# A change to a kernel

A Trainium2 kernel in Tile. Each change is traced through the code before it is run; then its result is given, and at the end why.

## The inputs

From the reference program:

~~~python
D_MODEL = 2048
BATCH = 1
SEQ = 256
DEPTH = 2
HEAD_DIM = 64
MIX_WIDTH = D_MODEL
A_WIDTH = MIX_WIDTH // 2
A_HEADS = A_WIDTH // HEAD_DIM
A_KV_HEADS = A_HEADS // 4
WINDOW = 128
B_WIDTH = MIX_WIDTH - A_WIDTH
POOL_WINDOWS = (2, 4, 8, 16)
POOL_GROUPS = len(POOL_WINDOWS)
POOL_GW = B_WIDTH // POOL_GROUPS
C_WIDTH = MIX_WIDTH // 2
C_HEADS = 4
C_DV = C_WIDTH // C_HEADS
C_DQK = C_DV // 2
C_CONV = 4
C_CHUNK = 64
FORGET_BIAS = 3.0
D_WIDTH = MIX_WIDTH - C_WIDTH
D_HEADS = D_WIDTH // HEAD_DIM
D_KV_HEADS = D_HEADS // 4
MOBA_BLOCK = 256
MOBA_TOPK = 3
MOBA_QCHUNK = 32
D_FF = 5632
FFN_CONV = 3
NORM_EPS = 1e-6
NEG_INF = -1e30
EVEN_IN = A_WIDTH + 2 * A_KV_HEADS * HEAD_DIM + B_WIDTH
ODD_IN = 2 * C_HEADS * C_DQK + 2 * C_WIDTH + 2 * C_HEADS + D_WIDTH + 2 * D_KV_HEADS * HEAD_DIM
N_EVEN = (DEPTH + 1) // 2
N_ODD = DEPTH // 2
kernel_name = 'hybrid_swa_pool_mlstm_moba_block'
_drawn_inputs = setup_inputs
def setup_inputs(seed: int = 0) -> dict:
    key = jax.random.key(seed)
    ks = jax.random.split(key, 25)
    D = D_MODEL
    def nrm(k, shape, s):
        return s * jax.random.normal(k, shape, jnp.float32)
    def gain(k, shape):
        return 1.0 + nrm(k, shape, 0.05)
    return {
        'x': nrm(ks[0], (BATCH, SEQ, D), 1.0),
        'c': nrm(ks[1], (BATCH, D), 1.0),
        'ada_w': nrm(ks[2], (DEPTH, D, 6 * D), D ** -0.5),
        'ada_b': nrm(ks[3], (DEPTH, 6 * D), 0.02),
        'norm_mix_pre': gain(ks[4], (DEPTH, D)),
        'norm_mix_post': gain(ks[5], (DEPTH, D)),
        'norm_ffn_pre': gain(ks[6], (DEPTH, D)),
        'norm_ffn_post': gain(ks[7], (DEPTH, D)),
        'ffn_w_up': nrm(ks[8], (DEPTH, D, 2 * D_FF), D ** -0.5),
        'ffn_conv_w': nrm(ks[9], (DEPTH, FFN_CONV, D_FF), FFN_CONV ** -0.5),
        'ffn_conv_b': nrm(ks[10], (DEPTH, D_FF), 0.02),
        'ffn_w_down': nrm(ks[11], (DEPTH, D_FF, D), D_FF ** -0.5),
        'ev_w_in': nrm(ks[12], (N_EVEN, D, EVEN_IN), D ** -0.5),
        'ev_w_out': nrm(ks[13], (N_EVEN, MIX_WIDTH, D), MIX_WIDTH ** -0.5),
        'ev_sinks': nrm(ks[14], (N_EVEN, A_HEADS), 1.0),
        'ev_pool_w': nrm(ks[15], (N_EVEN, POOL_GROUPS, POOL_GW, POOL_GW), POOL_GW ** -0.5),
        'ev_pool_b': nrm(ks[16], (N_EVEN, POOL_GROUPS, POOL_GW), 0.02),
        'ev_pool_scale': gain(ks[17], (N_EVEN, B_WIDTH)),
        'od_w_in': nrm(ks[18], (N_ODD, D, ODD_IN), D ** -0.5),
        'od_w_out': nrm(ks[19], (N_ODD, MIX_WIDTH, D), MIX_WIDTH ** -0.5),
        'od_conv_w': nrm(ks[20], (N_ODD, C_CONV, 2 * C_HEADS * C_DQK), C_CONV ** -0.5),
        'od_conv_b': nrm(ks[21], (N_ODD, 2 * C_HEADS * C_DQK), 0.02),
        'od_gate_b': jnp.concatenate([nrm(ks[22], (N_ODD, C_HEADS), 0.1),
                                      FORGET_BIAS + nrm(ks[23], (N_ODD, C_HEADS), 0.1)], axis=-1),
        'od_mh_norm': gain(ks[24], (N_ODD, C_WIDTH)),
    }
def setup_inputs(seed=0):
    import zlib
    import numpy as np
    out = dict(_drawn_inputs(seed))
    spreads = {}
    factors = {'ffn_conv_b': 6.084, 'ev_pool_b': 5.836, 'od_conv_b': 8.0, 'od_mh_norm': 13.896}
    for name, (base, spread) in spreads.items():
        noise = np.random.default_rng([zlib.crc32(name.encode()), seed]).standard_normal(out[name].shape)
        drawn = base * np.exp(spread * noise) if base else spread * noise
        out[name] = __import__('jax').numpy.asarray(drawn.astype(out[name].dtype))
    for name, factor in factors.items():
        out[name] = (out[name] * factor).astype(out[name].dtype)
    return out
~~~

## The kernel

This version passes the check below.

~~~python
from contextlib import ExitStack
import numpy as np
import concourse.bass as bass
import concourse.tile as tile
from concourse import mybir
from concourse._compat import with_exitstack
F32 = mybir.dt.float32
F32R = mybir.dt.float32r
AF = mybir.ActivationFunctionType
OP = mybir.AluOpType
AX = mybir.AxisListType
PSUM = bass.MemoryType.PSUM
D = 2048
T = 256
NK = D // 128
FF = 5632
NF = FF // 128
EPS = 1e-6
FAR = -2.6e32
FF_CHUNKS = ((0, 12), (12, 12), (24, 12), (36, 8))
SLOTS = (3, 2)
EARLY = (3, 5, 7, 9, 10)
ATAG = "aw"
GR = 37
N0 = 12
N1 = 24
ADA_0 = 48
ADA_FIRST = 1.0
PACE_0 = (2.7, 2.7, 1, 1, 0.5)
ADA_PACE = (0.8, 0.5, 0.3)
SH_M, SC_M, GT_M, SH_F, SC_F, GT_F = range(6)
PE_Q = 0
DVE_ADA = ([(0, s, b) for b in range(4 * PE_Q, NK) for s in (SC_F, SH_F)] + [(0, GT_F, b) for b in range(NK)]
           + [(1, s, b) for s in (SC_M, SH_M, GT_M, SC_F, SH_F, GT_F) for b in range(NK)])
PAIRS = [(8 * t + j, 8 * t + 4 + j) for t in range(2) for j in range(4)]
HEADS = np.array([64 * h + e for pr in PAIRS for h in pr for e in range(64)])
def cols(v):
    return v.reshape(-1, 128).T
def w_tiles(w):
    k, m = w.shape
    return w.reshape(k // 128, 128, m // 128, 128).transpose(2, 1, 0, 3)
def w_halves(w):
    k, m = w.shape
    return w.reshape(2, 8, 128, m // 256, 256).transpose(3, 0, 2, 1, 4).reshape(-1, 128, 8, 256)
def w_quarters(w):
    k, m = w.shape
    w = w.reshape(4, 4, 128, m // 512, 4, 128).transpose(0, 3, 2, 4, 1, 5)
    return w.reshape(4, m // 512, 128, 16, 128)
def w_moving(w):
    k, m = w.shape
    return w.reshape(k // 512, 4, 128, m // 512, 512).transpose(3, 0, 2, 1, 4)
def ada_quarters(sc, sh):
    w = np.stack([sc.reshape(D, 4, 4, 4, 32), sh.reshape(D, 4, 4, 4, 32)], axis=4)
    w = w.transpose(1, 0, 3, 4, 2, 5).reshape(4, 8, 2, 128, 1024)
    return w.transpose(0, 1, 3, 2, 4)
class Smalls:
    def __init__(self):
        self.at, self.n = {}, 0
    def add(self, name, n):
        self.at[name] = (self.n, n)
        self.n += n
SM = Smalls()
for l in range(2):
    SM.add(f"ada_b{l}", 96)
    for nm in ("norm_mix_pre", "norm_mix_post", "norm_ffn_pre", "norm_ffn_post"):
        SM.add(f"{nm}{l}", NK)
    SM.add(f"ffn_w{l}", 3 * NF)
    SM.add(f"ffn_b{l}", NF)
SM.add("pool_b", 8)
SM.add("pool_scale", 8)
SM.add("sinks", 16)
SM.add("od_w", 32)
SM.add("od_b", 8)
SM.add("mh", 8)
SM.add("gate_b", 2)
def lay_out(i):
    f = lambda n: np.asarray(i[n])
    a = {}
    a["x"] = f("x")[0]
    c = f("c")[0]
    a["c_col"] = cols(c)
    a["c_row"] = c[None]
    aw = f("ada_w")
    sec = lambda l, s: aw[l][:, s * D:(s + 1) * D]
    a["ada_m"] = ada_quarters(sec(0, SC_M), sec(0, SH_M))
    a["ada_f"] = ada_quarters(sec(0, SC_F), sec(0, SH_F))
    a["ada_g"] = sec(0, GT_M).reshape(D, NK, 4, 32).transpose(0, 2, 1, 3).reshape(NK, 128, D)
    a["ada_dve"] = np.stack([sec(l, s)[:, 128 * b:128 * b + 128].T for l, s, b in DVE_ADA])
    ev = f("ev_w_in")[0]
    a["ev_first"] = w_quarters(np.concatenate([ev[:, 1024:1280], ev[:, :1024][:, HEADS], ev[:, 1536:1792]], axis=1))
    a["ev_v"] = w_halves(ev[:, 1280:1536])
    a["ev_p"] = w_tiles(ev[:, 1792:])
    wo = f("ev_w_out")[0]
    a["ev_out"] = w_moving(np.concatenate([wo[:1024][HEADS], wo[1024:]]))
    a["pool_w"] = f("ev_pool_w")[0].reshape(4, 2, 128, 256).transpose(2, 0, 1, 3)
    od = f("od_w_in")[0]
    a["od_qk"] = w_tiles(od[:, :1024])
    a["od_v"] = w_halves(od[:, 1024:2048])
    a["od_o"] = w_tiles(od[:, 2048:3072])
    g = od[:, 3072:3080]
    z = np.zeros((D, 28), g.dtype)
    a["od_g"] = np.concatenate([g[:, :4], z, g[:, 4:]], axis=1).reshape(NK, 128, 36).transpose(1, 0, 2)
    q = od[:, 3080:4104][:, HEADS]
    a["od_first"] = w_quarters(np.concatenate([od[:, 4104:4360], q[:, :256]], axis=1))
    a["od_q"] = w_tiles(q[:, 256:])
    a["od_vd"] = w_halves(od[:, 4360:4616])
    wo = f("od_w_out")[0]
    a["od_out"] = w_moving(np.concatenate([wo[1024:][HEADS], wo[:1024]]))
    up, dn = f("ffn_w_up"), f("ffn_w_down")
    for l, n in ((0, N1), (1, 4)):
        pairs = up[l].reshape(D, 2, NF, 128)[:, ::-1, :n // 2].transpose(0, 2, 1, 3).reshape(D, 128 * n)
        a[f"up_first{l}"] = w_quarters(pairs)
    a["up"] = np.stack([w_tiles(up[l]) for l in range(2)])
    a["down"] = np.stack([w_moving(dn[l]) for l in range(2)])
    sm = np.zeros((128, SM.n), np.float32)
    def put(name, v):
        o, n = SM.at[name]
        sm[:, o:o + n] = v
    for l in range(2):
        put(f"ada_b{l}", cols(f("ada_b")[l]))
        for nm in ("norm_mix_pre", "norm_mix_post", "norm_ffn_pre", "norm_ffn_post"):
            put(f"{nm}{l}", cols(f(nm)[l]))
        put(f"ffn_w{l}", np.concatenate([cols(f("ffn_conv_w")[l][j]) for j in range(3)], axis=1))
        put(f"ffn_b{l}", cols(f("ffn_conv_b")[l]))
    put("pool_b", cols(f("ev_pool_b")[0].reshape(-1)))
    put("pool_scale", cols(f("ev_pool_scale")[0]))
    put("sinks", np.broadcast_to(f("ev_sinks")[0], (128, 16)))
    put("od_w", np.concatenate([cols(f("od_conv_w")[0][j]) for j in range(4)], axis=1))
    put("od_b", cols(f("od_conv_b")[0]))
    put("mh", cols(f("od_mh_norm")[0]))
    gb = np.zeros((128, 2), np.float32)
    gb[0:4, 0] = f("od_gate_b")[0][:4]
    gb[0:4, 1] = f("od_gate_b")[0][4:]
    put("gate_b", gb)
    a["smalls"] = sm
    return {k: np.ascontiguousarray(v) for k, v in a.items()}
@with_exitstack
def trunk(ctx: ExitStack, tc: tile.TileContext, A, out):
    nc = tc.nc
    const = ctx.enter_context(tc.tile_pool(name="const", bufs=1))
    wst = ctx.enter_context(tc.tile_pool(name="wst", bufs=4))
    whp = ctx.enter_context(tc.tile_pool(name="whp", bufs=6))
    wlp = ctx.enter_context(tc.tile_pool(name="wlp", bufs=5))
    gr = ctx.enter_context(tc.tile_pool(name="gr", bufs=GR))
    sml = ctx.enter_context(tc.tile_pool(name="sml", bufs=4))
    pp = ctx.enter_context(tc.tile_pool(name="pp", bufs=8, space=PSUM))
    ALL = slice(None)
    def granule(dt=F32, shape=(128, 2, T)):
        return gr.tile(list(shape), dt, name="g", tag="g")
    def half(name, dt=F32):
        return sml.tile([128, T], dt, name=name, tag="t", bufs=4)
    def bank(shape):
        return pp.tile(list(shape), F32, name="ps", tag="ps")
    smalls = const.tile([128, SM.n], F32, name="smalls")
    c_col = const.tile([128, NK], F32, name="c_col")
    c_rep = const.tile([128, NK, 32], F32, name="c_rep")
    c_row = const.tile([128, D], F32, name="c_row")
    X = [const.tile([128, D], F32, name=f"x{t}") for t in range(2)]
    nc.sync.dma_start(c_col, A["c_col"])
    nc.scalar.activation(c_col, c_col, AF.Silu)
    nc.vector.tensor_copy(c_rep, c_col[:, :, None].to_broadcast([128, NK, 32]))
    def x_part(t, c):
        return X[t][:, 512 * c:512 * c + 512]
    def sm(name, j=None, n=1):
        o, w = SM.at[name]
        return smalls[:, o:o + w] if j is None else smalls[:, o + j:o + j + n]
    ones = const.tile([128, 128], F32, name="ones")
    nc.vector.memset(ones, 1.0)
    ones_r = const.tile([128, 128], F32R, name="ones_r")
    nc.vector.tensor_copy(ones_r, ones)
    ident = const.tile([128, 128], F32, name="ident")
    nc.gpsimd.affine_select(ident, ones, pattern=[[-1, 128]], compare_op=OP.is_equal, fill=0.0,
                            base=0, channel_multiplier=1)
    eps = const.tile([128, 1], F32, name="eps")
    nc.vector.memset(eps, EPS)
    dist = const.tile([128, 384], F32, name="dist")
    def distances(windowed):
        for q0, cs in ((0, slice(0, 128)), (128, slice(128, 384))):
            n = cs.stop - cs.start
            d = dist[:, cs]
            nc.gpsimd.iota(d, pattern=[[1, n]], base=-q0, channel_multiplier=-1, allow_small_or_imprecise_dtypes=True)
            nc.gpsimd.affine_select(d, d, pattern=[[-1, n]], compare_op=OP.is_ge, fill=FAR,
                                    base=q0, channel_multiplier=1)
            if windowed and q0:
                nc.gpsimd.affine_select(d, d, pattern=[[1, n]], compare_op=OP.is_gt, fill=FAR,
                                        base=128 - q0, channel_multiplier=-1)
        return dist
    after = const.tile([128, T], F32, name="after")
    nc.gpsimd.memset(after, 0.0)
    nc.gpsimd.affine_select(after, after, pattern=[[1, T]], compare_op=OP.is_ge, fill=-1e32,
                            base=0, channel_multiplier=-1)
    class Behind:
        gen, pace, due, count, fillers = iter(()), 0.0, 0.0, 0, []
        marks, marked = (), 0
        def push(self):
            with ExitStack() as after_norm:
                if self.marked > 0:
                    self.marked -= 1
                    for ins in self.marks:
                        after_norm.enter_context(tc.issue_after(ins))
                next(self.gen, None)
            self.count += 1
        def step(self):
            self.due += self.pace
            while self.due >= 1:
                self.due -= 1
                self.push()
            for f in list(self.fillers):
                if next(f, 1) == 1:
                    self.fillers.remove(f)
        def fill(self, f):
            self.fillers.append(f)
            return f
        def drain(self, *fs):
            for f in fs:
                for _ in f:
                    pass
                if f in self.fillers:
                    self.fillers.remove(f)
        def finish(self):
            for _ in self.gen:
                pass
    behind = Behind()
    def load(src, shape=(128, NK, 128), tag="w"):
        w = wst.tile(list(shape), F32, name="w", tag=tag, bufs=SLOTS[tag == "a"])
        nc.sync.dma_start(w, src)
        return w
    def split(src, hi, lo):
        nc.scalar.activation(hi, src, AF.Copy)
        nc.vector.tensor_tensor(lo, src, hi.bitcast(F32), op=OP.subtract)
    def load_split(src, shape=(128, NK, 128)):
        w = load(src, shape)
        n = shape[1]
        parts = []
        for i in range(2):
            a, b = (n // 2) * i, n if i else n // 2
            hi = whp.tile([128, b - a, shape[2]], F32R, name="whi", tag="whi")
            lo = wlp.tile([128, b - a, shape[2]], F32R, name="wlo", tag="wlo")
            split(w[:, a:b, :], hi, lo)
            parts.append((hi, lo))
        behind.step()
        def at(i):
            hi, lo = parts[i // (n // 2) if i < n else 1]
            i %= n // 2
            return hi[:, i, :], lo[:, i, :]
        return at
    def mm3(ps, lhs, rhs, first, last, **kw):
        (lh, ll), (rh, rl) = lhs, rhs
        nc.tensor.matmul(ps, lh, rh, start=first, stop=False, **kw)
        nc.tensor.matmul(ps, lh, rl, start=False, stop=False, **kw)
        nc.tensor.matmul(ps, ll, rh, start=False, stop=last, **kw)
    def products(srcs, act, nk=NK):
        W = [load_split(s, (128, nk, 128)) for s in srcs]
        PS = [bank((128, T)) for _ in srcs]
        for k in range(nk):
            for w, ps in zip(W, PS):
                mm3(ps, w(k), act(k), k == 0, k == nk - 1)
        return PS
    def first_products(name, norm, between, pre=()):
        groups = A[name].shape[1]
        acc = [bank((128, 2, T)) for _ in range(2 * groups)]
        PS = [acc[m // 2][:, m % 2, :] for m in range(4 * groups)]
        for q in range(4):
            norm.scale(slice(4 * q, 4 * q + 4))
            for k in range(4 * q, 4 * q + 4):
                norm.tile(k)
            with ExitStack() as behind_norm:
                if q == 0:
                    for ins in norm.marks:
                        behind_norm.enter_context(tc.issue_after(ins))
                W = list(pre) if q == 0 else []
                W += [load_split(A[name][q, g]) for g in range(len(W), groups)]
                for g in range(groups):
                    for k in range(4):
                        for m in range(4):
                            mm3(PS[4 * g + m], W[g](4 * m + k), norm.tile(4 * q + k),
                                q + k == 0 and m % 2 == 0, q == 3 and k == 3, skip_group_check=True)
                        between(q, 4 * g + k)
        return PS
    def first_halves(name, norm, between, pre, done):
        groups = A[name].shape[1] // 2
        n = 4 * groups
        def banks():
            acc = [bank((128, 2, T)) for _ in range(n // 2)]
            return acc, [acc[m // 2][:, m % 2, :] for m in range(n)]
        def part(PS, g, q, last, W=None):
            W = W or load_split(A[name][q, g])
            for k in range(4):
                for m in range(4):
                    mm3(PS[4 * (g % groups) + m], W(4 * m + k), norm.tile(4 * q + k),
                        q + k == 0 and m % 2 == 0, k == 3 and q == last, skip_group_check=True)
        def quarter(q):
            norm.scale(slice(4 * q, 4 * q + 4))
            for k in range(4 * q, 4 * q + 4):
                norm.tile(k)
        acc, PS = banks()
        for q in range(2):
            quarter(q)
            with ExitStack() as behind_norm:
                if q == 0:
                    for ins in norm.marks:
                        behind_norm.enter_context(tc.issue_after(ins))
                for g in range(groups):
                    part(PS, g, q, 1, pre[g] if q == 0 and g < len(pre) else None)
                    between()
        held = []
        for a in acc:
            h = granule()
            nc.scalar.activation(h, a, AF.Copy)
            held += [h[:, 0, :], h[:, 1, :]]
        acc, PS = banks()
        for q in range(4):
            if q > 1:
                quarter(q)
            for g in range(groups):
                part(PS, groups + g, q, 3)
                between()
        out = {}
        for m in range(n):
            out[n + m] = PS[m]
        yield out
        for g in range(groups):
            acc = [bank((128, 2, T)) for _ in range(2)]
            PS = {4 * g + m: acc[m // 2][:, m % 2, :] for m in range(4)}
            W = [load_split(A[name][q, g]) for q in (2, 3)]
            for q in (2, 3):
                for k in range(4):
                    for m in range(4):
                        mm3(PS[4 * g + m], W[q - 2](4 * m + k), norm.tile(4 * q + k),
                            q + k == 2 and m % 2 == 0, q == 3 and k == 3, skip_group_check=True)
            for m in PS:
                nc.vector.tensor_tensor(held[m], PS[m], held[m], op=OP.add)
            yield {m: held[m] for m in PS}
    def product(src, act):
        return products([src], act)[0]
    def drain(g):
        for _ in g:
            pass
    def tok(a, t):
        return tuple(p[:, 128 * t:128 * t + 128] for p in a)
    def product_tok(srcs, act, dst):
        ps = [bank((128, 256)) for _ in range(2)]
        for h, src in enumerate(srcs):
            w = load_split(src, (128, 8, 256))
            for k in range(8):
                for t in range(2):
                    mm3(ps[t], tok(act(8 * h + k), t), w(k), h + k == 0, h == 1 and k == 7)
        for t in range(2):
            nc.scalar.activation(dst[:, t, :], ps[t], AF.Copy)
    mod = {(l, s): const.tile([128, NK], F32, name=f"mod{l}{s}") for l in range(2) for s in range(6)}
    ada_b = lambda l, s: sm(f"ada_b{l}", s * NK, NK)
    def ada_pair(name, q, sc, sh):
        ps = bank((128, 8, 32))
        for k2 in range(8):
            w = load(A[name][q, k2], (128, 2, 1024), ATAG[k2 % 2] if sc == SC_M else "a")
            for r in range(2):
                k = 2 * k2 + r
                for j in range(4):
                    nc.tensor.matmul(ps[32 * j:32 * j + 32], c_rep[:, k, :], w[:, r, 256 * j:256 * j + 256],
                                     start=k == 0, stop=k == NK - 1, tile_position=(0, 32 * j))
            if k2 < 7:
                yield
        tr = sml.tile([128, 8, 32], F32, name="tr", tag="t", bufs=4)
        nc.vector.transpose(tr.rearrange("p a b -> p (a b)"), ps.rearrange("p a b -> p (a b)"))
        c = slice(4 * q, 4 * q + 4)
        for s, a in ((sc, 0), (sh, 4)):
            nc.vector.tensor_tensor(mod[0, s][:, c], tr[:, a:a + 4, 0], ada_b(0, s)[:, c], op=OP.add)
        yield
    def ada_gate():
        ps = bank((128, 512))
        for k in range(NK):
            w = load(A["ada_g"][k], (128, 1, D), "a")
            for j in range(4):
                nc.tensor.matmul(ps[32 * j:32 * j + 32, :], c_rep[:, k, :], w[:, 0, 512 * j:512 * j + 512],
                                 start=k == 0, stop=k == NK - 1, tile_position=(0, 32 * j))
            if k < NK - 1:
                yield
        for i in range(2):
            c = slice(8 * i, 8 * i + 8)
            tr = sml.tile([128, 8, 32], F32, name="tr", tag="t", bufs=4)
            nc.vector.transpose(tr.rearrange("p a b -> p (a b)"), ps[:, 256 * i:256 * i + 256])
            nc.vector.tensor_tensor(mod[0, GT_M][:, c], tr[:, :, 0], ada_b(0, GT_M)[:, c], op=OP.add)
        yield
    def ada_rows(n0, n1):
        for n in range(n0, n1):
            l, s, b = DVE_ADA[n]
            m = mod[l, s][:, b:b + 1]
            w = load(A["ada_dve"][n], (128, 1, D), "a")[:, 0, :]
            nc.vector.scalar_tensor_tensor(w, w, 1.0, c_row, op0=OP.mult, op1=OP.mult, accum_out=m)
            nc.vector.tensor_tensor(m, m, ada_b(l, s)[:, b:b + 1], op=OP.add)
            yield
    def rstd2(ss):
        st = sml.tile([128, 2, 2], F32, name="r2", tag="r2", bufs=3)
        m, r = st[:, 0, :], st[:, 1, :]
        nc.vector.tensor_reduce(m, ss, axis=AX.X, op=OP.add)
        root = nc.scalar.activation(m, m, AF.Sqrt, bias=eps, scale=1.0 / D)
        nc.vector.reciprocal(r, m)
        return r, root
    def sums():
        return sml.tile([128, 2, 4], F32, name="ss", tag="ss", bufs=4)
    def square_sum(src, acc):
        nc.scalar.activation(granule(shape=(128, 512)), src, AF.Square, accum_out=acc)
    class Norm:
        def __init__(self, ss, l, sc, sh, gain):
            r, root = rstd2(ss)
            self.diag = []
            for t in range(2):
                d = sml.tile([128, 128], F32, name="diag", tag="diag", bufs=2)
                last = nc.vector.tensor_scalar(d, ident, r[:, t:t + 1], None, op0=OP.mult)
                self.diag.append(d)
            self.marks = [root.ins, last.ins]
            behind.marks, behind.marked = self.marks, 4
            self.s = sml.tile([128, NK], F32, name="s", tag="s", bufs=2)
            self.sc, self.b, self.gain = mod[l, sc], mod[l, sh], sm(gain)
            self.H = {}
        def scale(self, c):
            nc.vector.scalar_tensor_tensor(self.s[:, c], self.sc[:, c], 1.0, self.gain[:, c], op0=OP.add, op1=OP.mult)
        def tile(self, k):
            if k not in self.H:
                ps = bank((128, T))
                for t in range(2):
                    nc.tensor.matmul(ps[:, 128 * t:128 * t + 128], X[t][:, 128 * k:128 * k + 128], self.diag[t],
                                     start=True, stop=True)
                h = half("h")
                nc.scalar.activation(h, ps, AF.Identity, scale=self.s[:, k:k + 1], bias=self.b[:, k:k + 1])
                g = granule(F32R)
                nc.vector.tensor_copy(g[:, 0, :], h)
                nc.vector.tensor_tensor(g[:, 1, :], h, g[:, 0, :].bitcast(F32), op=OP.subtract)
                self.H[k] = g[:, 0, :], g[:, 1, :]
            return self.H[k]
    def preload_sqrt(src):
        d = sml.tile([128, 1], F32, name="d", tag="d", bufs=1)
        nc.scalar.activation(d, src, AF.Sqrt)
    class Post:
        def __init__(self, l, gt, gain, then):
            self.l, self.gt, self.gain, self.then = l, gt, gain, then
            self.Y = {}
            self.ss = sums()
        def gates(self):
            a = sml.tile([128, NK], F32, name="a", tag="a", bufs=1)
            ar = sml.tile([128, 2, NK], F32R, name="ar", tag="ar", bufs=1)
            nc.vector.tensor_tensor(a, mod[self.l, self.gt], sm(self.gain), op=OP.mult)
            nc.vector.tensor_copy(ar[:, 0, :], a)
            nc.vector.tensor_tensor(ar[:, 1, :], a, ar[:, 0, :].bitcast(F32), op=OP.subtract)
            def diagonals(q):
                dg = []
                for e in range(2):
                    dg.append(granule(F32R, (128, 4, 128)))
                    nc.vector.tensor_tensor(dg[e], ident[:, None, :].to_broadcast([128, 4, 128]),
                                            ar[:, e, 4 * q:4 * q + 4].bitcast(F32)[:, :, None].to_broadcast([128, 4, 128]),
                                            op=OP.mult)
                return dg
            dg = diagonals(0)
            yield
            self.row = []
            for q in range(4):
                ps = bank((128, 512))
                for e in range(2):
                    nc.tensor.matmul(ps, ones_r, dg[e].rearrange("p a b -> p (a b)"), start=e == 0, stop=e == 1)
                if q < 3:
                    dg = diagonals(q + 1)
                self.row.append(granule(shape=(128, 512)))
                nc.scalar.activation(self.row[q], ps, AF.Copy)
                yield
        def take(self, c, PS, first, last):
            for t in range(2):
                ps = PS[t]
                if first:
                    self.Y[c, t] = granule(shape=(128, 512))
                y = self.Y[c, t]
                if first and last:
                    square_sum(ps, self.ss[:, t, c:c + 1])
                    nc.vector.tensor_tensor(y, ps, self.row[c], op=OP.mult)
                elif first:
                    nc.scalar.activation(y, ps, AF.Copy)
                else:
                    nc.vector.tensor_tensor(y, ps, y, op=OP.add)
                    if last:
                        square_sum(y, self.ss[:, t, c:c + 1])
                        nc.vector.tensor_tensor(y, y, self.row[c], op=OP.mult)
        def finish(self, each):
            r, _ = rstd2(self.ss)
            for c in range(4):
                for t in range(2):
                    x = x_part(t, c)
                    nc.vector.scalar_tensor_tensor(x, self.Y[c, t], r[:, t:t + 1], x, op0=OP.mult, op1=OP.add)
                    each(t, c, x)
        def finish_norm(self, *norm):
            ss = sums()
            self.finish(lambda t, c, x: square_sum(x, ss[:, t, c:c + 1]))
            return Norm(ss, *norm)
    def product_rows(srcs, acts, post, c, first, last):
        if last and post.l == 0 and post.gt == GT_M:
            behind.pace = PACE_0[1 + c]
        elif last and c == 3:
            behind.pace = 0
        if last and c == 1:
            post.filler = behind.fill(post.gates())
        ps = [bank((128, 512)) for _ in range(2)]
        n = len(acts)
        for q, src in enumerate(srcs):
            w = load_split(src, (128, 4, 512))
            if last and post.then and c == 3 and 4 * q + 4 == n:
                post.pre = [load_split(A[post.then][0, 0])]
            for k in range(4):
                a = acts[4 * q + k]
                for t in range(2):
                    mm3(ps[t], tok(a, t), w(k), q + k == 0, 4 * q + k == n - 1)
        if not last:
            post.take(c, ps, first, last)
        elif c == 0:
            post.held = ps
        else:
            if c == 1:
                behind.drain(post.filler)
                post.take(0, post.held, first, last)
            post.take(c, ps, first, last)
            if c == 2:
                preload_sqrt(post.ss[:, 0, 0:1])
    def key_halves(PS):
        kz = []
        for ps in PS:
            g = granule()
            nc.gpsimd.memset(g, 0.0)
            for e in range(2):
                nc.scalar.activation(g[64 * e:64 * e + 64, e, :], ps[64 * e:64 * e + 64, :], AF.Copy)
                kz.append(g[:, e, :])
        return kz
    def scores(q, kz, mask, h, sink):
        ps = bank((128, 384))
        nc.tensor.matmul(ps[:, 0:128], q[:, 0:128], kz[:, 0:128], start=True, stop=True)
        nc.tensor.matmul(ps[:, 128:384], q[:, 128:256], kz, start=True, stop=True)
        p = sml.tile([128, 384], F32, name="p", tag="p", bufs=6)
        nc.vector.scalar_tensor_tensor(p, mask, 2.0 ** (-(h + 1) / 2), ps, op0=OP.mult, op1=OP.add)
        st = sml.tile([128, 8], F32, name="st", tag="st", bufs=4)
        nm, den, es, rc = (st[:, 2 * i:2 * i + 2] for i in range(4))
        seg = (slice(0, 128), slice(128, 384))
        for i in range(2):
            nc.vector.reduce_max(nm[:, i:i + 1], p[:, seg[i]], axis=AX.X)
        if sink is None:
            nc.vector.tensor_scalar(nm, nm, -1.0, None, op0=OP.mult)
        else:
            nc.vector.tensor_scalar(nm, nm, sink, -1.0, op0=OP.max, op1=OP.mult)
            nc.scalar.activation(es, nm, AF.Exp, bias=sink)
        for i in range(2):
            nc.scalar.activation(p[:, seg[i]], p[:, seg[i]], AF.Exp, bias=nm[:, i:i + 1],
                                 accum_out=den[:, i:i + 1])
        if sink is not None:
            nc.vector.tensor_tensor(den, den, es, op=OP.add)
        nc.vector.reciprocal(rc, den)
        for i in range(2):
            nc.vector.tensor_scalar(p[:, seg[i]], p[:, seg[i]], rc[:, i:i + 1], None, op0=OP.mult)
        return p
    def attention(Q, kz, v, mask, sinks, mix):
        P = None
        for t in range(len(PAIRS) + 1):
            while len(Q) <= min(t, len(PAIRS) - 1):
                yield
            PT = []
            if t:
                for p in P:
                    ps = bank((128, 384))
                    for i in range(3):
                        nc.tensor.transpose(ps[:, 128 * i:128 * i + 128], p[:, 128 * i:128 * i + 128], ident)
                    PT.append(sml.tile([128, 384], F32, name="pt", tag="p", bufs=6))
                    nc.scalar.activation(PT[-1], ps, AF.Copy)
            if t < len(PAIRS):
                P = [scores(Q[t], kz[h // 4], mask, h, None if sinks is None else sinks(h)) for h in PAIRS[t]]
            if t:
                po = bank((128, T))
                for e, h in enumerate(PAIRS[t - 1]):
                    o = po[64 * e:64 * e + 64]
                    vs = lambda i: v[:, i, 64 * (h // 4):64 * (h // 4) + 64]
                    nc.tensor.matmul(o, vs(0), PT[e][:, 0:256], start=True, stop=False, tile_position=(0, 64 * e))
                    nc.tensor.matmul(o[:, 128:256], vs(1), PT[e][:, 256:384], start=False, stop=True,
                                     tile_position=(0, 64 * e))
                split(po, *mix(t - 1))
            yield
    class Copies:
        def __init__(self):
            self.g, self.e = None, 1
        def new(self):
            self.e ^= 1
            if self.e == 0:
                self.g = granule()
            return self.g[:, self.e, :]
        def copy(self, ps, **kw):
            d = self.new()
            nc.scalar.activation(d, ps, AF.Copy, **kw)
            return d
    def new_mix():
        M = {}
        def mix(k):
            if k not in M:
                g = granule(F32R)
                M[k] = g[:, 0, :], g[:, 1, :]
            return M[k]
        return mix
    def tiles(name):
        a = A[name]
        return [a[i] for i in range(a.shape[0])]
    def project_out(name, mix, post):
        for c in range(4):
            product_rows([A[name][c, q] for q in range(4)], [mix(k) for k in range(NK)], post, c, True, True)
        return post
    def pool_consts():
        t = const.tile([128, 16], F32, name="pos")
        nc.gpsimd.iota(t, pattern=[[1, 16]], base=1, channel_multiplier=0, allow_small_or_imprecise_dtypes=True)
        r = const.tile([128, 4, 16], F32, name="rec")
        for g in range(4):
            nc.vector.tensor_scalar(r[:, g, :], t, float(2 << g), None, op0=OP.min)
        nc.vector.reciprocal(r, r)
        return r
    def pool_tile(g, ps, rec):
        pd = sml.tile([128, 16 + T], F32, name="pd", tag="p", bufs=6)
        nc.gpsimd.memset(pd[:, 0:16], 0.0)
        nc.scalar.activation(pd[:, 16:], ps, AF.Copy)
        s = pd
        for i in range(g + 1):
            n, lag = (2 << i) - 1, 1 << i
            z = sml.tile([128, 16 + T], F32, name="pz", tag="p", bufs=6)
            nc.gpsimd.tensor_tensor(z[:, n:], s[:, n:], s[:, n - lag:16 + T - lag], op=OP.add)
            s = z
        d = half("pdiff")
        nc.vector.scalar_tensor_tensor(d, s[:, 16:], 1.0 / (2 << g), pd[:, 16:], op0=OP.mult, op1=OP.subtract)
        nc.vector.tensor_tensor(d[:, 0:16], s[:, 16:32], rec[:, g, :], op=OP.mult)
        nc.vector.tensor_tensor(d[:, 0:16], d[:, 0:16], pd[:, 16:32], op=OP.subtract)
        return d
    def pool_group(g, ds, pw, mix):
        for m in range(2):
            ps = bank((128, T))
            for k in range(2):
                nc.tensor.matmul(ps, pw[:, g, k, 128 * m:128 * m + 128], ds[k], start=k == 0, stop=k == 1)
            j = 2 * g + m
            y = half("py")
            nc.vector.tensor_scalar(y, ps, sm("pool_b", j), sm("pool_scale", j), op0=OP.add, op1=OP.mult)
            split(y, *mix(8 + j))
    def even_layer():
        quarters = [ada_pair("ada_m", q, SC_M, SH_M) for q in range(4)]
        for _ in range(4):
            next(quarters[0])
        for t in range(2):
            for c in range(4):
                nc.sync.dma_start(x_part(t, c), A["x"][128 * t:128 * t + 128, 512 * c:512 * c + 512])
        nc.sync.dma_start(smalls, A["smalls"])
        ss = sums()
        for t in range(2):
            for c in range(4):
                square_sum(x_part(t, c), ss[:, t, c:c + 1])
        norm = Norm(ss, 0, SC_M, SH_M, "norm_mix_pre0")
        drain(quarters[0])
        def between(q, g):
            if q == 0 and g == 4:
                nc.sync.dma_start(c_row, A["c_row"].to_broadcast([128, D]))
                nc.scalar.activation(c_row, c_row, AF.Silu)
            if q < 3 and g in EARLY:
                next(quarters[q + 1])
            if q < 3 and g == N0 - 1:
                drain(quarters[q + 1])
        PS = first_products("ev_first", norm, between)
        act = norm.tile
        kz = key_halves(PS[0:2])
        Q = Copies()
        Q = [Q.copy(ps, scale=0.125) for ps in PS[2:10]]
        behind.pace = PACE_0[0]
        v = granule()
        product_tok(tiles("ev_v"), act, v)
        rec = pool_consts()
        pw = load(A["pool_w"], (128, 4, 2, 256))
        mix = new_mix()
        att = behind.fill(attention(Q, kz, v, distances(True), lambda h: sm("sinks", h), mix))
        ds = [pool_tile(0, PS[10], rec), pool_tile(0, PS[11], rec)]
        next(att)
        pool_group(0, ds, pw, mix)
        src = tiles("ev_p")
        for g in range(1, 4):
            ds = []
            for e in range(2):
                ps = product(src[2 * g - 2 + e], act)
                ds.append(pool_tile(g, ps, rec))
            pool_group(g, ds, pw, mix)
        post = Post(0, GT_M, "norm_mix_post0", "up_first0")
        behind.drain(att)
        return project_out("ev_out", mix, post)
    def gate_rows(act):
        w = load_split(A["od_g"], (128, NK, 36))
        ps = bank((128, T))
        for k in range(NK):
            mm3(ps[0:36, :], w(k), act(k), k == 0, k == NK - 1)
        raw = granule(shape=(128, T))
        nc.gpsimd.memset(raw, 0.0)
        nc.scalar.activation(raw[0:36, :], ps[0:36, :], AF.Copy)
        return raw
    def gates(raw, res):
        pf = bank((128, T))
        nc.tensor.matmul(pf[0:4, :], ident[:, 32:36], raw, start=True, stop=True)
        fi = granule()
        f, i = fi[0:4, 0, :], fi[0:4, 1, :]
        gb = sm("gate_b")
        nc.vector.tensor_scalar(f, pf[0:4, :], gb[0:4, 1:2], None, op0=OP.add)
        nc.vector.tensor_scalar(i, raw[0:4, :], gb[0:4, 0:1], None, op0=OP.add)
        ea = granule()
        e, lf = ea[0:4, 0, :], ea[0:4, 1, :]
        nc.scalar.activation(e, f, AF.Abs)
        nc.scalar.activation(e, e, AF.Exp, scale=-1.0)
        nc.scalar.activation(e, e, AF.Ln, bias=1.0)
        nc.vector.scalar_tensor_tensor(lf, f, 0.0, e, op0=OP.min, op1=OP.subtract)
        bm = granule()
        zero, b = bm[0:4, 0, :], bm[0:4, 1, :]
        nc.vector.memset(zero, 0.0)
        nc.vector.tensor_tensor_scan(b, lf, zero, 0.0, op0=OP.add, op1=OP.add)
        gm = granule()
        nc.gpsimd.memset(gm, 0.0)
        ib = granule(shape=(128, T))
        nc.gpsimd.memset(ib, 0.0)
        nc.vector.tensor_tensor(ib[0:4, :], i, b, op=OP.subtract)
        nc.vector.tensor_tensor_scan(gm[0:4, 0, :], ib[0:4, :], zero, 0.0, op0=OP.max, op1=OP.max)
        nc.vector.tensor_tensor(gm[0:4, 1, :], b, gm[0:4, 0, :], op=OP.add)
        yield
        yield
        pc = bank((128, 2, 4))
        for t in range(2):
            nc.tensor.matmul(pc[:, t, :], ib[:, 128 * t:128 * t + 128], ident[:, 0:4], start=True, stop=True)
        ibc = sml.tile([128, 2, 4], F32, name="ibc", tag="ibc", bufs=1)
        nc.vector.tensor_copy(ibc, pc)
        res += [gm, ibc]
    def mlstm(QK, V, gates, done):
        W, FL, NUM, SUM = {}, {}, {}, {}
        keep = Copies()
        while len(gates) < 2:
            yield
        gm, ibc = gates
        def weights(h):
            q, k = QK[h], QK[4 + h]
            sel = sml.tile([128, 128], F32, name="sel", tag="t", bufs=4)
            nc.vector.tensor_scalar(sel, ones, ident[:, h:h + 1], None, op0=OP.mult)
            pg = bank((128, 2, T))
            nc.tensor.matmul(pg, sel, gm, start=True, stop=True)
            w = sml.tile([128, 384], F32, name="wd", tag="p", bufs=6)
            nc.vector.scalar_tensor_tensor(w[:, 0:256], pg[:, 0, :], -1.0, after, op0=OP.mult, op1=OP.add)
            nc.vector.scalar_tensor_tensor(w[:, 256:384], pg[:, 0, 128:256], -1.0, after[:, 0:128],
                                           op0=OP.mult, op1=OP.add)
            nc.scalar.activation(w[:, 0:256], w[:, 0:256], AF.Exp, bias=ibc[:, 0, h:h + 1])
            nc.scalar.activation(w[:, 256:384], w[:, 256:384], AF.Exp, bias=ibc[:, 1, h:h + 1])
            FL[h] = half("fl")
            nc.scalar.activation(FL[h], pg[:, 1, :], AF.Exp, scale=-1.0)
            ps = bank((128, 384))
            nc.tensor.matmul(ps[:, 0:256], k[:, 0:128], q, start=True, stop=True)
            nc.tensor.matmul(ps[:, 256:384], k[:, 128:256], q[:, 128:256], start=True, stop=True)
            nc.vector.scalar_tensor_tensor(w, ps, 128.0 ** -0.5, w, op0=OP.mult, op1=OP.mult)
            W[h] = w
        def values(h):
            w, fl = W[h], FL[h]
            pd = bank((128, T))
            nc.tensor.matmul(pd, ones, w[:, 0:256], start=True, stop=False)
            nc.tensor.matmul(pd[:, 128:256], ones, w[:, 256:384], start=False, stop=True)
            den = half("den")
            nc.scalar.activation(den, pd, AF.Abs)
            nc.vector.tensor_tensor(fl, den, fl, op=OP.max)
            nc.vector.reciprocal(fl, fl)
            NUM[h] = granule()
            SUM[h] = granule()
            for m in range(2):
                pn = bank((128, T))
                vs = lambda t: V[h][:, t, 128 * m:128 * m + 128]
                nc.tensor.matmul(pn, vs(0), w[:, 0:256], start=True, stop=False)
                nc.tensor.matmul(pn[:, 128:256], vs(1), w[:, 256:384], start=False, stop=True)
                nc.vector.tensor_tensor(NUM[h][:, m, :], pn, fl, op=OP.mult)
                nc.scalar.activation(SUM[h][:, m, :], NUM[h][:, m, :], AF.Square)
        def squares(h):
            pr = bank((128, T))
            for m in range(2):
                nc.tensor.matmul(pr, ones, SUM[h][:, m, :], start=m == 0, stop=m == 1)
            SUM[h] = keep.copy(pr)
        for i in range(6):
            while len(V) < min(i, 4):
                yield
            if i < 4:
                weights(i)
            if 0 < i < 5:
                values(i - 1)
            if i > 1:
                squares(i - 2)
            yield
        for h in range(4):
            ms = SUM[h]
            nc.scalar.activation(ms, ms, AF.Sqrt, bias=eps, scale=1.0 / 256)
            nc.vector.reciprocal(ms, ms)
            nc.vector.tensor_tensor(NUM[h], NUM[h], ms[:, None, :].to_broadcast([128, 2, T]), op=OP.mult)
            done.append(NUM[h])
            if h % 2:
                yield
    def odd_layer(norm, pre):
        def between(q, g):
            if q == 1:
                behind.pace = ADA_PACE[1]
        PS = first_products("od_first", norm, between, pre)
        act = norm.tile
        kz = key_halves(PS[:2])
        Q = []
        qc = Copies()
        for ps in PS[2:]:
            Q.append(qc.copy(ps, scale=0.125))
        v = granule()
        product_tok(tiles("od_vd"), act, v)
        mix = new_mix()
        att = behind.fill(attention(Q, kz, v, distances(False), None, mix))
        for src in tiles("od_q"):
            Q.append(qc.copy(product(src, act), scale=0.125))
        G = []
        gate = behind.fill(gates(gate_rows(act), G))
        keep = Copies()
        QK = []
        for t, src in enumerate(tiles("od_qk")):
            ps = product(src, act)
            z = keep.new()
            cw = lambda j: sm("od_w", 8 * j + t)
            nc.scalar.activation(z, ps, AF.Identity, scale=cw(3), bias=sm("od_b", t))
            for lag in (1, 2, 3):
                nc.vector.scalar_tensor_tensor(z[:, lag:], ps[:, :T - lag], cw(3 - lag), z[:, lag:],
                                               op0=OP.mult, op1=OP.add)
            QK.append(z)
        behind.drain(gate)
        for z in QK:
            nc.scalar.activation(z, z, AF.Silu)
        src = tiles("od_v")
        C, V = [], []
        mem = behind.fill(mlstm(QK, V, G, C))
        for h in range(4):
            v = granule()
            product_tok(src[2 * h:2 * h + 2], act, v)
            V.append(v)
        behind.drain(att)
        O = Copies()
        os = []
        post = Post(1, GT_M, "norm_mix_post1", "up_first1")
        def finish(t):
            c, o = C[t // 2][:, t % 2, :], os[t]
            nc.vector.scalar_tensor_tensor(c, c, sm("mh", t), o, op0=OP.mult, op1=OP.mult)
            split(c, *mix(8 + t))
        n = 0
        for t, src in enumerate(tiles("od_o")):
            ps = product(src, act)
            os.append(O.new())
            nc.scalar.activation(os[t], ps, AF.Sigmoid)
            while n < t and n // 2 < len(C):
                finish(n)
                n += 1
        behind.drain(mem)
        for t in range(n, 8):
            finish(t)
        return project_out("od_out", mix, post)
    def ffn(l, norm, pre):
        act = norm.tile
        post = Post(l, GT_F, f"norm_ffn_post{l}", None if l else "od_first")
        up = A["up"][l]
        dn = A["down"][l]
        cw = lambda j, t: sm(f"ffn_w{l}", NF * j + t)
        def gated(f, pg, pu):
            z = half("z")
            nc.scalar.activation(z, pg, AF.Identity, scale=cw(2, f), bias=sm(f"ffn_b{l}", f))
            for lag in (1, 2):
                nc.vector.scalar_tensor_tensor(z[:, lag:], pg[:, :T - lag], cw(2 - lag, f), z[:, lag:],
                                               op0=OP.mult, op1=OP.add)
            nc.scalar.activation(z, z, AF.Gelu_apprx_tanh)
            nc.vector.tensor_tensor(z, pu, z, op=OP.mult)
            g = granule(F32R)
            split(z, g[:, 0, :], g[:, 1, :])
            return g[:, 0, :], g[:, 1, :]
        for ci, (f0, n) in enumerate(FF_CHUNKS):
            hid, PS = {}, []
            if ci == 0:
                def between(q, g):
                    if l == 0 and q < 2 and behind.count < ADA_0 and (g % 2 or (q, g) > (1, 8)):
                        behind.push()
                    while (l, q, g) == (0, 1, N0 - 1) and behind.count < ADA_0:
                        behind.push()
                    if q == 2:
                        behind.pace = ADA_PACE[2 * l]
                def behind_half():
                    if behind.count < ADA_0:
                        behind.due += ADA_FIRST
                        while behind.due >= 1:
                            behind.due -= 1
                            behind.push()
                    else:
                        behind.pace = ADA_PACE[0]
                if l == 0:
                    ready = first_halves("up_first0", norm, behind_half, pre, None)
                    for some in ready:
                        for m in sorted(some)[::2]:
                            hid[m // 2] = gated(m // 2, some[m], some[m + 1])
                    behind.pace = ADA_PACE[0]
                else:
                    PS = first_products(f"up_first{l}", norm, between, pre)
            for f in range(f0, f0 + n):
                if f in hid:
                    continue
                if 2 * f < len(PS):
                    pg, pu = PS[2 * f:2 * f + 2]
                else:
                    pg = product(up[NF + f], act)
                    pu = product(up[f], act)
                hid[f] = gated(f, pg, pu)
            hid = [hid[f] for f in range(f0, f0 + n)]
            last = ci == len(FF_CHUNKS) - 1
            for c in range(4):
                product_rows([dn[c, f0 // 4 + q] for q in range(n // 4)], hid, post, c, ci == 0, last)
        return post
    def turns(*gens):
        gens = list(gens)
        while gens:
            for g in list(gens):
                if next(g, 1) == 1:
                    gens.remove(g)
                else:
                    yield
    def chain(*gens):
        for g in gens:
            yield from g
    behind.gen = chain(turns(ada_gate(), chain(*(ada_pair("ada_f", q, SC_F, SH_F) for q in range(PE_Q)), ada_rows(0, NK))),
                       ada_rows(NK, len(DVE_ADA)))
    post = even_layer()
    for l in range(2):
        if l:
            norm = post.finish_norm(1, SC_M, SH_M, "norm_mix_pre1")
            post = odd_layer(norm, post.pre)
        norm = post.finish_norm(l, SC_F, SH_F, f"norm_ffn_pre{l}")
        post = ffn(l, norm, post.pre)
    post.finish(lambda t, c, x: nc.sync.dma_start(out[128 * t:128 * t + 128, 512 * c:512 * c + 512], x))
def kernel(**inputs):
    import concourse.bacc as _bacc
    from concourse.bass_utils import run_bass_kernel_spmd as _run
    nc = _bacc.Bacc("TRN2", target_bir_lowering=False, num_devices=1)
    arrays, aps = {}, {}
    for name, a in lay_out(inputs).items():
        arrays[f"in_{name}_dram"] = a
        aps[name] = nc.dram_tensor(f"in_{name}_dram", a.shape, mybir.dt.from_np(a.dtype), kind="ExternalInput").ap()
    out = nc.dram_tensor("out_0_dram", (T, D), F32, kind="ExternalOutput").ap()
    with tile.TileContext(nc) as tc:
        trunk(tc, aps, out)
    r = _run(nc, [arrays], core_ids=[0])
    return np.asarray(r.results[0]["out_0_dram"])[None]
~~~

## The check

Each version is built for the chip and then run in the instruction-level simulator with its race detector on. The run must end, and the outputs must be finite and agree with the reference within bounds. A version can fail by a data race, a semaphore race, a deadlock, NaN or inf, wrong values, a read of memory that it has not written, or a refusal by the build. The simulator fills memory that was never written with NaN and refuses most reads of bytes that still belong to an earlier tile. Tile gives a tile its slot at its first write; tiles of one tag take their slots in the order in which the code first writes them, while other ready work may be reordered; a deadlock over slots is found when the kernel is built.

## Change 1, to the kernel above

~~~diff
--- before.py
+++ after.py
@@ -26,7 +26,7 @@
 N1 = 24
 ADA_0 = 48
 ADA_FIRST = 1.0
-PACE_0 = (2.7, 2.7, 1, 1, 0.5)
+PACE_0 = (1.5,1.5,1,1,0.5)
 ADA_PACE = (0.8, 0.5, 0.3)
 SH_M, SC_M, GT_M, SH_F, SC_F, GT_F = range(6)
 PE_Q = 0
~~~

### Trace

1. The diff has one hunk. `PACE_0` goes from `(2.7, 2.7, 1, 1, 0.5)` to `(1.5,1.5,1,1,0.5)`: entries 0 and 1 fall, the rest stay. The tuple sets `behind.pace`, so it moves when `behind.gen` is advanced. That generator issues the "a" weight loads, one PSUM bank in `ada_gate`, and the writes of `mod[0, GT_M]`, `mod[0, SC_F]`, `mod[0, SH_F]` and later sections. No shape, tag or index changes.

2. Order inside the generator. With `PE_Q = 0` it is `turns(ada_gate(), chain(ada_rows(0, NK)))` and then `ada_rows(NK, ...)`. `ada_gate` yields for k = 0..14, then after the final block, 16 times in all. `ada_rows(0, 16)` also yields 16 times. `turns` alternates, so push 1 is gate k=0, push 2 is row 0, push 3 is gate k=1, and push 32 is row 15. Gate k=15 together with `nc.vector.tensor_tensor(mod[0, GT_M][:, c], tr[:, :, 0], ...)` runs in push 31. These are the only writes of `mod[0, GT_M]`; the `DVE_ADA` rows hold GT_M only for layer 1.

3. First reader of that tile. `Post.gates` has `nc.vector.tensor_tensor(a, mod[self.l, self.gt], sm(self.gain), op=OP.mult)`. It is a generator, so its body starts at the first `next`. It is registered by `if last and c == 1: post.filler = behind.fill(post.gates())`, and `step()` advances fillers after that step's pushes. Is the count at least 31 by then?

4. Counting steps. Before `behind.pace = PACE_0[0]` the pace is 0.0 and `due` is 0, so the steps in `first_products` push nothing; its `between` advances `quarters`, another set of generators. After it:
   - `product_tok(tiles("ev_v"), ...)`: 256 columns in two halves, 2 calls of `load_split`, 2 steps.
   - `pw = load(...)`: `load` makes no step.
   - `ev_p`: 2560 - 1792 = 768 columns, 6 tiles, 6 steps.
   - `behind.drain(att)` advances only `att`.
   - `project_out`, c = 0: pace is `PACE_0[1]`, 4 quarters, 4 steps.
   - c = 1: pace is `PACE_0[2]` = 1; q = 0 gives one step, then `gates` starts.

5. Check with the old numbers: 8·2.7 + 4·2.7 = 32.4, plus 1 gives 33.4, so 33 pushes precede the read. Push 31 is among them, and the order held.

6. With the new numbers: the first steps give due 1.5 (1 push, 0.5 left), then 2.0 (2 pushes), so three pushes per two steps. After 8 steps the count is 12, after c = 0 it is 18, and the first step of c = 1 makes it 19. Push 19 is gate k = 9. `ada_gate` still has k = 10..15 and both transposes ahead. The read in `gates` is therefore issued 12 pushes before the write.

7. Could something else force the gate earlier? `behind.drain(post.filler)` drains `gates` itself, not `behind.gen`. `behind.finish` is never called. The catch-up in `between` belongs to the ffn, after `project_out`. `mod` comes from `const.tile([128, NK], F32, ...)` with no memset. Nothing closes the gap. Could dependency tracking move the read behind the later write? Dependencies follow program order, so the later write is a write after read and must wait for the reader. The read finds no earlier writer for any of the 16 columns.

8. Remaining users of the slower pace. After c = 1 the count is 22, after c = 2 it is 26, and c = 3 with its 5 steps (one for `post.pre`) brings 28.5. `norm.scale` for quarter 0 of the ffn needs rows 0..7, which is push 16: fine. Quarter 1 needs rows 8..15, push 32. Three `behind_half` calls and two steps at 0.5 bring 32.5, so 32: just enough. Quarter 2 needs push 40; q = 1 brings 37 and the second pass's q = 0 and 1 bring about 46: fine. Quarter 3 needs push 48, and the next quarter's pushes reach it. Only GT_M is late.

9. Weighing. The early read of `mod[0, GT_M]` is fixed by trace order, so it occurs on every schedule. The tile's bytes have never been written when VectorE multiplies them by the gain. Any NaN in `a`, in the gate rows and in X would be a consequence of that read. No race or semaphore fault precedes it, and slot use does not grow. The forecast is a failure as a read of never-written memory at the first line of `gates`.

Verdict before the run: it reads memory that it has not written, or goes out of bounds (chance of passing: 3 in 100).

### Result

The version read memory that it had not written, or went out of bounds.

~~~text
RuntimeError: Attempt to read data for sbuf tensor mod02_101 (id: 20) accessed memory that's uninitialized
~~~

## Trying a fix

Step 6 found this fault. `mod02_101` is the tile named `mod{l}{s}` with l = 0 and s = `GT_M` = 2, read by `gates` at push 19, before push 31 writes it. This repair supplies pushes up to 31 before the filler starts.

~~~diff
--- before.py
+++ after.py
@@ -496,4 +496,6 @@
             behind.pace = 0
         if last and c == 1:
+            while behind.count < 2 * NK - 1:
+                behind.push()
             post.filler = behind.fill(post.gates())
         ps = [bank((128, 512)) for _ in range(2)]
~~~

The loop lifts the count from 18 to 31 before `gates` is registered, so both gate writes precede the read. Later the count is 41 at the end of `project_out`, and 48 is passed before quarter 2 of the ffn norm; layer 1 stays far ahead. The new risk is a burst of 13 pushes on the two "a" slots, but these are used in turn and the gate's PSUM bank is already held. A pass is very likely. Chance of passing: 93 in 100.

The patched version passed the check.

The pass confirms that both gate writes now precede the read. The patch cures the order and keeps the new `PACE_0`; the patched version was not run on a chip. It gives up part of the even spread: 13 pushes are traced together before the first step of c = 1. By the code's count, `PACE_0[1]` at 4.5 would also do, since 12 + 18 + 1 = 31, but that takes back that entry's cut.

## Why change 1 failed

Tile orders accesses by trace order, so it can only hold a later write behind an earlier read; it never supplies the missing writer. The rule comes from the code's generator order and from the result. Before the change only the old pace protected the read. A chip would be harmed too: by the code, no memset or other write precedes the read, so stale SBUF bytes would scale the mixer output. Not run on a chip.

The trace in hindsight. The forecast was right, by the true cause. Steps 2 and 6 decided it, and their counts hold on a recount, as do 33.4 in step 5 and 28.5, 32.5, 37 and 46 in step 8. The failing run settles the doubt of step 7, whether anything else forces the gate earlier: nothing does. The trace named no second fault. Its tightest other count, 32 pushes for quarter 1 of the ffn norm, gains room in the patched version: 41 pushes are already made when `project_out` ends.

To carry over. When a pacing constant of a background generator falls, count the pushes made before each first read of what it produces, and compare with the push in which that write is traced, interleaving included.
